# A change to a kernel

A Trainium2 kernel in Tile. Each change is traced through the code before it is run; then its result is given, and at the end why.

## The inputs

From the reference program:

~~~python
D_MODEL = 2048
BATCH = 1
SEQ = 256
DEPTH = 1
RMS_EPS = 1e-6
GLA_HEADS = 4
GLA_DK = D_MODEL // 2 // GLA_HEADS
GLA_DV = D_MODEL // GLA_HEADS
GLA_QK = GLA_HEADS * GLA_DK
GLA_V = GLA_HEADS * GLA_DV
GLA_GATE_RANK = 16
GLA_TAU = 16.0
GLA_CHUNK = 64
DSA_HEADS = 16
DSA_HEAD_DIM = 128
DSA_W = DSA_HEADS * DSA_HEAD_DIM
IDX_HEADS = 8
IDX_DIM = 64
IDX_TOPK_MAX = 256
DSA_QBLOCK = 64
ROPE_THETA = 500000.0
ROPE_FRACTION = 4
D_FF = -(-8 * D_MODEL // (3 * 256)) * 256
N_MOD = 6
IN_SPLITS = (GLA_QK, GLA_QK, GLA_V, GLA_V, GLA_GATE_RANK,
             DSA_W, DSA_W, DSA_W,
             IDX_HEADS * IDX_DIM, IDX_DIM, IDX_HEADS,
             D_MODEL, D_MODEL)
IN_WIDTH = sum(IN_SPLITS)
kernel_name = "hybrid_gla_dsa_gated_merge_adaln"
_drawn_inputs = setup_inputs
def setup_inputs(seed: int = 0) -> dict:
    key = jax.random.key(seed)
    ks = jax.random.split(key, 17)
    f32 = jnp.float32
    def dense(k, shape, fan_in):
        return jax.random.normal(k, shape, f32) * (fan_in ** -0.5)
    x = jax.random.normal(ks[0], (BATCH, SEQ, D_MODEL), f32)
    c = jax.random.normal(ks[1], (BATCH, D_MODEL), f32)
    positions = jnp.broadcast_to(jnp.arange(SEQ, dtype=jnp.int32)[None, :], (BATCH, SEQ))
    norm1_gain = 1.0 + 0.02 * jax.random.normal(ks[2], (DEPTH, D_MODEL), f32)
    norm2_gain = 1.0 + 0.02 * jax.random.normal(ks[3], (DEPTH, D_MODEL), f32)
    w_ada = dense(ks[4], (DEPTH, D_MODEL, N_MOD * D_MODEL), D_MODEL)
    b_ada = 0.02 * jax.random.normal(ks[5], (DEPTH, N_MOD * D_MODEL), f32)
    w_in = dense(ks[6], (DEPTH, D_MODEL, IN_WIDTH), D_MODEL)
    gla_gate_up = dense(ks[7], (DEPTH, GLA_GATE_RANK, GLA_QK), GLA_GATE_RANK)
    gla_gate_bias = 0.1 * jax.random.normal(ks[8], (DEPTH, GLA_QK), f32)
    gla_norm_gain = 1.0 + 0.02 * jax.random.normal(ks[9], (DEPTH, GLA_V), f32)
    w_branch_gla = dense(ks[10], (DEPTH, GLA_V, D_MODEL), GLA_V)
    w_branch_dsa = dense(ks[11], (DEPTH, DSA_W, D_MODEL), DSA_W)
    w_merge_out = dense(ks[12], (DEPTH, D_MODEL, D_MODEL), D_MODEL)
    w_ffn_gate_up = dense(ks[13], (DEPTH, D_MODEL, 2 * D_FF), D_MODEL)
    w_ffn_down = dense(ks[14], (DEPTH, D_FF, D_MODEL), D_FF)
    final_norm_gain = 1.0 + 0.02 * jax.random.normal(ks[15], (D_MODEL,), f32)
    return {"x": x, "c": c, "positions": positions,
            "norm1_gain": norm1_gain, "norm2_gain": norm2_gain,
            "w_ada": w_ada, "b_ada": b_ada, "w_in": w_in,
            "gla_gate_up": gla_gate_up, "gla_gate_bias": gla_gate_bias,
            "gla_norm_gain": gla_norm_gain, "w_branch_gla": w_branch_gla,
            "w_branch_dsa": w_branch_dsa, "w_merge_out": w_merge_out,
            "w_ffn_gate_up": w_ffn_gate_up, "w_ffn_down": w_ffn_down,
            "final_norm_gain": final_norm_gain}
def setup_inputs(seed=0):
    import zlib
    import numpy as np
    out = dict(_drawn_inputs(seed))
    spreads = {}
    factors = {'norm2_gain': 4.21, 'gla_gate_bias': 3.529, 'gla_norm_gain': 8.0, 'final_norm_gain': 2.745}
    for name, (base, spread) in spreads.items():
        noise = np.random.default_rng([zlib.crc32(name.encode()), seed]).standard_normal(out[name].shape)
        drawn = base * np.exp(spread * noise) if base else spread * noise
        out[name] = __import__('jax').numpy.asarray(drawn.astype(out[name].dtype))
    for name, factor in factors.items():
        out[name] = (out[name] * factor).astype(out[name].dtype)
    return out
~~~

## The kernel

This version passes the check below. Parts that the changes do not touch are left out, as marked.

~~~python
from collections import deque
from contextlib import ExitStack
import concourse.bass as bass
import concourse.tile as tile
from concourse import mybir
F32 = mybir.dt.float32
F32R = mybir.dt.float32r
I32 = mybir.dt.int32
AF = mybir.ActivationFunctionType
ALU = mybir.AluOpType
AX = mybir.AxisListType
PSUM = bass.MemoryType.PSUM
D = 2048
S = 256
KT = D // 128
DFF = 5632
EPS = 1e-6
C_Q, C_V, C_R, C_LR = 0, 2048, 4096, 6144
C_DQ, C_DK, C_DV, C_IDX, C_GA, C_GB = 6160, 8208, 10256, 12304, 12888, 14936
SMALL = (16, 8, 4, 2, 1)
RAW_BUFS = 3
EARLY_RAWS = 3
HL_BUFS = 4
AHEAD = 2
INIT_KTS = (4, 4, 4, 4)
ADA_DONE = 8
ADA_LEAD = (0, 2, 4)
MID = 2
NORM_STEPS = "p 01 11 p p 20 21 30 31"
NORM_DONE = "0000 1233 3333 4557 7777 7777"
SLOT = 3.6
ORDER = "d0 a0 a1 d1 a2 a3 d2 y0 y1 d3 y2 y3"
FF_PARTS = ((0, 4), (4, 4), (8, 3))
NEG = -1.0e30
FILL = -3.0e38
TAKEN = -3.4e38
TWO_PI_PARTS = (6.0, 0.25, 0.03125, 0.001953125, -1.7817820413768004e-05)
PI = 3.141592653589793
class Mm:
    def __init__(self, w, k0, nk, c0, nc, grp, first, last):
        self.w, self.k0, self.nk, self.c0, self.nc = w, k0, nk, c0, nc
        self.grp, self.first, self.last = grp, first, last
        self.by_token = self.defer = False
        self.home = ()
        self.ahead = AHEAD
class Grp:
    def __init__(self, act, evac, need=None, late=False, cost=0.6):
        self.act, self.evac, self.need, self.late, self.cost, self.ps = act, evac, need, late, cost, None
        self.mid = None
class Lr:
    pass
class Ada:
    def __init__(self, c0, nc, nseg, j0, nj, acc, pre=None):
        self.c0, self.nc, self.nseg, self.j0, self.nj, self.acc, self.pre = c0, nc, nseg, j0, nj, acc, pre
        self.by_seg = False
class Call:
    def __init__(self, fn):
        self.fn = fn
class Thread:
    def __init__(self):
        self.q, self.cur = deque(), None
    def add(self, gen):
        self.q.append(gen)
    def step(self):
        while True:
            if self.cur is None:
                if not self.q:
                    return None
                self.cur = self.q.popleft()
            try:
                return next(self.cur) or 0.0
            except StopIteration:
                self.cur = None
    def drain(self, until=lambda: False):
        while not until():
            if self.step() is None:
                return
def tile_layer(tc, x, c, positions, norm1_gain, norm2_gain, w_ada, b_ada, w_in, gate_up, gate_bias,
               gla_gain, w_gla, w_dsa, w_merge, w_ffn_up, w_ffn_down, final_gain, cst, out):
    nc = tc.nc
    pe, act, dve, pool, sp = nc.tensor, nc.scalar, nc.vector, nc.gpsimd, nc.sync
    with (
        tc.tile_pool(name="const", bufs=1) as cp,
        tc.tile_pool(name="stream", bufs=1) as stp,
        tc.tile_pool(name="big", bufs=1) as bp,
        tc.tile_pool(name="psum", bufs=1, space=PSUM) as pp,
        ExitStack() as late_pools,
        tc.manual_schedule(),
    ):
        early = ExitStack()
        wp = early.enter_context(tc.tile_pool(name="early", bufs=1))
        serial = [0]
        def name(s):
            serial[0] += 1
            return f"{s}_{serial[0]}"
        def psum_main():
            return pp.tile([128, 512], F32, tag="pm", bufs=4, name=name("pm"))
        def psum_aux():
            return pp.tile([128, 512], F32, tag="pa", bufs=3, name=name("pa"))
        def psum_held():
            return pp.tile([128, 512], F32, tag="ph", bufs=1, name=name("ph"))
        def g8(tag, dt=F32, shape=(128, D)):
            return bp.tile(list(shape), dt, tag=tag, bufs=1 if tag in ("gC", "gD") else 2, name=name(tag))
        def parts8(tag):
            return g8(tag, F32R, (128, 8, S))
        def hpair():
            return bp.tile([128, KT, 2, S], F32R, tag="h", bufs=1, name=name("h"))
        def work(tag, bufs, shape, dt=F32):
            return wp.tile(list(shape), dt, tag=tag, bufs=bufs, name=name(tag))
        def t4(tag):
            return work(tag, 4 if tag == "mm" else 1, [128, 2, 512])
        def t2(tag):
            return work(tag, 2, [128, 384])
        cc = cp.tile([128, 528], F32, name="cc")
        act.dma_start(cc, cst)
        ident, mask, invf = cc[:, 0:128], cc[:, 128:512], cc[:, 512:528]
        maskv = mask.rearrange("p (l t i) -> p l t i", l=6, t=2)
        craw = cp.tile([128, 16], F32, name="craw")
        sp.dma_start(craw, c.rearrange("(p j) -> p j", j=16))
        xs = [g8("gB") for _ in range(2)]
        for t in range(2):
            sp.dma_start(xs[t], x[t * 128:(t + 1) * 128, :])
        rows = work("rows", 1, [128, 2, 128])
        rows0, rows1 = rows[:, 0], rows[:, 1]
        act.dma_start(rows0[0:96, :], b_ada.rearrange("(r q) -> r q", q=128))
        act.dma_start(rows0[96:112, :], norm1_gain.rearrange("(r q) -> r q", q=128))
        act.dma_start(rows1[0:16, :], norm2_gain.rearrange("(r q) -> r q", q=128))
        act.dma_start(rows1[16:32, :], gla_gain.rearrange("(r q) -> r q", q=128))
        act.dma_start(rows1[32:40, :], gate_bias.rearrange("(r q) -> r q", q=128))
        posi = cp.tile([128, 2], I32, name="posi")
        act.dma_start(posi, positions.rearrange("(t p) -> p t", p=128), allow_slow_non_contiguous=True)
        ones = cp.tile([128, 128], F32, name="ones")
        pool.memset(ones, 1.0)
        half = cp.tile([128, 2], F32, name="half")
        pool.memset(half, -0.5)
        sc = cp.tile([128, 16], F32, name="sc")
        act.activation(sc, craw, AF.Silu)
        cols = cp.tile([128, 152], F32, name="cols")
        pcol = psum_aux()
        pe.transpose(pcol[:, 0:112], rows0[0:112, :], ident[0:112, 0:112])
        pe.transpose(pcol[:, 112:152], rows1[0:40, :], ident[0:40, 0:40])
        dve.tensor_copy(cols, pcol[:, 0:152])
        b_sh1, b_sc1, b_sh2, b_sc2 = (cols[:, i * 16:i * 16 + 16] for i in (0, 1, 3, 4))
        n1c, n2c, gngc, gbc = cols[:, 96:112], cols[:, 112:128], cols[:, 128:144], cols[:, 144:152]
        mods = cp.tile([128, 4, KT], F32, name="mods")
        A1, B1, A2, B2 = (mods[:, i, :] for i in range(4))
        posf = cp.tile([128, 2], F32, name="posf")
        ang = cp.tile([128, 2, 16], F32, name="ang")
        kf = cp.tile([128, 2, 16], F32, name="kf")
        sin = cp.tile([128, 2, 16], F32, name="sin")
        cos = cp.tile([128, 2, 16], F32, name="cos")
        def rope_tables():
            pool.tensor_copy(posf, posi)
            for t in range(2):
                dve.tensor_scalar_mul(ang[:, t], invf, posf[:, t:t + 1])
            dve.tensor_scalar(kf, ang, 1.0 / (2 * PI), 12582912.0, ALU.mult, ALU.add)
            dve.tensor_scalar_sub(kf, kf, 12582912.0)
            for part in TWO_PI_PARTS:
                dve.scalar_tensor_tensor(ang, kf, -part, ang, ALU.mult, ALU.add)
            dve.tensor_scalar_add(cos, ang, PI / 2)
            dve.tensor_scalar(kf, cos, PI, -2 * PI, ALU.is_gt, ALU.mult)
# ... lines 162 to 166 left out
        def rstd_of(ss, n, k):
            pool.tensor_scalar(ss, ss, 1.0 / n, EPS, ALU.mult, ALU.add)
            pool.tensor_tensor(ss, ss, half[:, 0:k], ALU.pow)
        def mean_of_three(ss):
            pool.tensor_tensor(ss[:, :, 0], ss[:, :, 0], ss[:, :, 1], ALU.add)
            pool.tensor_tensor(ss[:, :, 0], ss[:, :, 0], ss[:, :, 2], ALU.add)
            pool.tensor_scalar(ss[:, :, 0], ss[:, :, 0], 1.0 / D, EPS, ALU.mult, ALU.add)
        def last_rstd(dst, ss, t):
            pool.tensor_scalar(dst, ss[:, t, 3:4], 1.0 / D, ss[:, t, 0:1], ALU.mult, ALU.add)
            pool.tensor_tensor(dst, dst, half[:, 0:1], ALU.pow)
        qa, qb, qc, qn = Thread(), Thread(), Thread(), Thread()
        state = {}
        h1 = hpair()
        def act_h(h):
            return lambda kt: (h[:, kt, 0, :], h[:, kt, 1, :])
        def act_g8(hi, lo):
            return lambda kt: (hi[kt // 8][:, kt % 8, :], lo[kt // 8][:, kt % 8, :])
        items = []
        def add_group(w, c0, ncol, grp, k0=0, nkt=KT, extra=None):
            for k in range(k0, k0 + nkt, 4):
                nk = min(4, k0 + nkt - k)
                items.append(Mm(w, k, nk, c0, ncol, grp, k == k0, k + nk == k0 + nkt))
                if extra:
                    extra()
        def by_token(at):
            items[at].defer = items[at + 1].by_token = True
        def load(it):
            if it.extra:
                raw = work("raw", EARLY_RAWS, [128, D])
            else:
                raw = stp.tile([128, D], F32, tag="raw", bufs=RAW_BUFS, name=name("raw"))
# ... lines 198 to 211 left out
        def pre_ada(it):
            if it.pre:
                it.pre()
            a = it.acc()
            segs = [slice(i, i + 1) for i in range(it.nseg)] if it.by_seg else [slice(0, it.nseg)]
            for g in segs:
                for j in range(it.nj):
# ... lines 219 to 224 left out
        def pre_mm(it, rests_last=False):
            it.hl = []
            if isinstance(it, Lr):
                it.both = (stp.tile([128, 1024], F32R, tag="hi", bufs=HL_BUFS, name=name("hi"))[:, 0:KT * 32]
                           .rearrange("p (k v n) -> p k v n", k=KT, v=2))
                hv, lv, src = it.both[:, :, 0], it.both[:, :, 1], it.raw[:, :, 0:16]
                act.copy(hv, src)
                dve.tensor_sub(lv, src, hv.bitcast(F32))
                yield
                return
# ... lines 235 to 238 left out
            for k in range(0, nk, per):
                src = it.raw[:, k:k + min(per, nk - k)]
                m = src.shape[1]
                if home:
                    hv, lv = (h[:, k:k + m] for h in home)
                else:
                    hv, lv = (stp.tile([128, 1024], F32R, tag=v, bufs=HL_BUFS, name=name(v))[:, 0:m * ncol]
                              .rearrange("p (k n) -> p k n", k=m) for v in ("hi", "lo"))
                act.copy(hv, src)
                it.hl.append((hv, lv))
                rests.append(lambda lv=lv, src=src, hv=hv: dve.tensor_sub(lv, src, hv.bitcast(F32)))
                if not rests_last:
                    rests.pop()()
# ... lines 252 to 255 left out
        def pre(its):
            gens = [(pre_ada if isinstance(it, Ada) else pre_mm)(it) for it in its]
            while gens:
                for g in gens[:]:
                    if next(g, gens) is gens:
                        gens.remove(g)
        def main(it):
            if isinstance(it, Lr):
                ps = psum_main()
                for kt in range(KT):
                    pe.matmul(ps[0:32], it.both[:, kt].rearrange("p v n -> p (v n)"),
                              h1[:, kt].rearrange("p a t -> p (a t)"), start=kt == 0, stop=kt == KT - 1)
                it.evac(ps)
                return
            g = it.grp
            if it.first:
                g.ps = [psum_main() for _ in range(2)]
                g.deferred = []
            parts = [(hv[:, k], lv[:, k]) for hv, lv in it.hl for k in range(hv.shape[1])]
            def products(it, parts, k, t):
                kt = it.k0 + k
                if g.need:
                    g.need(kt, t)
                xh, xl = g.act(kt)
                hv, lv = parts[k]
                o = g.ps[t][:, 0:it.nc]
                a, b = xh[:, t * 128:(t + 1) * 128], xl[:, t * 128:(t + 1) * 128]
                pe.matmul(o, a, hv, start=it.first and k == 0, stop=False)
                pe.matmul(o, a, lv, start=False, stop=False)
                pe.matmul(o, b, hv, start=False, stop=it.last and k == it.nk - 1)
            for k in range(it.nk):
                for t in range(1 if it.defer or it.by_token else 2):
# ... lines 288 to 304 left out
            def loads():
                nonlocal ld
                while ld < len(raws):
                    kind = raws[ld].extra
                    held = sum(it.extra == kind for it in raws[pr:ld])
                    if held >= (EARLY_RAWS if kind else RAW_BUFS):
                        return
                    load(raws[ld])
                    ld += 1
# ... lines 314 to 330 left out
            def pre_steps(**order):
                nonlocal pr, pre_mms
                yield from pre_mm(raws[pr], **order)
                pr += 1
                pre_mms += 1
                loads()
# ... lines 337 to 367 left out
        def first_norm():
            ss = cp.tile([128, 2, 4], F32, name="ss1")
            for t in range(2):
                for n in range(4):
                    junk = psum_main()
                    act.activation(junk, xs[t][:, n * 512:(n + 1) * 512], AF.Square, accum_out=ss[:, t, n:n + 1])
            s1 = cp.tile([128, 2, 2], F32, name="s1")
            pool.tensor_tensor(s1, ss[:, :, 0:2], ss[:, :, 2:4], ALU.add)
            pool.tensor_tensor(s1[:, :, 0], s1[:, :, 0], s1[:, :, 1], ALU.add)
            rstd_of(s1[:, :, 0], D, 2)
            for t in range(2):
                act.mul(xs[t], xs[t], s1[:, t, 0:1])
        def mod_columns(ps, n, A, B, bsc, bsh, gain):
            dve.tensor_tensor(B, ps[:, 0:n], bsh, ALU.add)
            dve.tensor_tensor(A, ps[:, n:2 * n], bsc, ALU.add)
            dve.scalar_tensor_tensor(A, A, 1.0, gain, ALU.add, ALU.mult)
        def modulated(kts, h, A, B, temp, on_act, between=None):
            for kt in kts:
                src = xs[kt // 8][:, (kt % 8) * S:(kt % 8 + 1) * S]
                tmp = temp()
                act.activation(h[:, kt, 0, :], src, AF.Identity, bias=B[:, kt:kt + 1], scale=A[:, kt:kt + 1])
                if on_act:
                    act.activation(tmp, src, AF.Identity, bias=B[:, kt:kt + 1], scale=A[:, kt:kt + 1])
                else:
                    dve.tensor_scalar(tmp, src, A[:, kt:kt + 1], B[:, kt:kt + 1], ALU.mult, ALU.add)
                if between:
                    between(kt)
                dve.tensor_sub(h[:, kt, 1, :], tmp, h[:, kt, 0, :].bitcast(F32))
        adac = bp.tile([128, D], F32, tag="acc", bufs=1, name="acc")
        def column_sums(blocks, dst):
            for i in range(0, len(blocks), 4):
                ps = psum_aux()
                part = blocks[i:i + 4]
                for j, b in enumerate(part):
                    pe.transpose(ps[:, j * 128:(j + 1) * 128], b, ident)
                dve.reduce_sum(dst[:, i:i + len(part)], ps[:, 0:len(part) * 128].rearrange("p (j c) -> p j c", c=128), AX.X)
        def transpose_x():
            pts = {}
            for k in range(0, KT, 2):
                pts[k] = psum_main() if k % 4 else psum_aux()
                for i in range(2):
                    for t in range(2):
                        pe.transpose(pts[k][:, i * S + t * 128:i * S + t * 128 + 128],
                                     xs[t][:, (k + i) * 128:(k + i + 1) * 128], ident)
                for w in sorted(pts):
                    if min(2 * w + 4, KT) <= k + 2:
                        act.copy(xs[w // 8][:, (w % 8) * S:(w % 8 + 2) * S], pts.pop(w))
        def init_columns(s, k0, nk):
            a2 = init_acc(s, nk)
            pc = cp.tile([128, 2 * nk], F32, name=name("pc"))
            column_sums([a2[:, seg, a * 128:(a + 1) * 128] for seg in range(2) for a in range(nk)], pc)
            kk = slice(k0, k0 + nk)
            mod_columns(pc, nk, A1[:, kk], B1[:, kk], b_sc1[:, kk], b_sh1[:, kk], n1c[:, kk])
        def init_modulate(k0, nk, on_act=True, between=None):
            modulated(range(k0, k0 + nk), h1, A1, B1, lambda: work("mod", 2, [128, S]), on_act, between)
        def first_slice():
            split = state["pre_steps"](rests_last=True)
            next(split)
            init_columns(*slices[0])
            init_modulate(*slices[0][1:], False, lambda kt: kt % 2 == 0 and next(split, None))
            next(split, None)
# ... lines 429 to 431 left out
        def init_evac(s, g):
            dst = (qk, vv, rr)[g // 4]
            o = (g % 4) * 512
            def f(ps):
                for t in range(2):
                    d = dst[t][:, o:o + 512]
                    if s == 0:
                        act.copy(d, ps[t])
                    else:
                        dve.tensor_tensor(d, d, ps[t], ALU.add)
            return f
        def init_acc(s, nk):
            w = nk * 128
            a = adac[:, (s % 2) * 1024:(s % 2) * 1024 + 2 * w] if w <= 512 else adac[:, 0:2 * w]
            return a.rearrange("p (s n) -> p s n", s=2)
        def init_ada(s, k0, nk):
            w = nk * 128
            nj = max(1, D // (2 * w))
            nj = 16 // -(-16 // nj)
            a = init_acc(s, nk)
            return [Ada(k0 * 128, w, 2, j0, nj, lambda: a) for j0 in range(0, 16, nj)]
# ... lines 453 to 457 left out
        def first_transposes():
            first_norm()
            transpose_x()
# ... lines 461 to 480 left out
        def init_end():
            nonlocal wp
            early.close()
            wp = late_pools.enter_context(tc.tile_pool(name="work", bufs=1))
            rope_tables()
            state["gup"] = t4("fC")[0:32].rearrange("p a b -> p (a b)")
            for i in range(2):
                act.dma_start(state["gup"][i * 16:(i + 1) * 16], gate_up)
            state["at"] = work("AT", 1, [128, 3, 128])
            state["dg"] = work("dg", 1, [128, 2, 32])
            pool.memset(state["at"], 0.0)
            pool.memset(state["dg"], 0.0)
        items.append(Call(init_end))
        def lr_evac(ps):
            lrT = t2("PT")
            act.copy(lrT[0:32, 0:S], ps[0:32, 0:S])
            dve.tensor_tensor(lrT[0:16, 0:S], lrT[0:16, 0:S], ps[0:16, S:2 * S], ALU.add)
            state["lrT"] = lrT
            state["lr"] = True
            qa.add(gla())
# ... lines 501 to 505 left out
        def gla():
# ... lines 507 to 573 left out
            def small(pg, l, lhs, rhs):
                for kb in range(8):
                    o = pg[(kb % 4) * 32:(kb % 4) * 32 + 32, (l * 2 + kb // 4) * 32:(l * 2 + kb // 4) * 32 + 32]
                    for d in range(2):
                        cs = slice(d * S + kb * 32, d * S + kb * 32 + 32)
                        pe.matmul(o, lhs[:, cs], rhs[:, cs], start=d == 0, stop=d == 1)
            prep(0, pairs[0])
            yield 1.6
            for h in range(4):
                pg = psum_held()
                q_, k_ = qT[:, h * 512:(h + 1) * 512], kT[:, h * 512:(h + 1) * 512]
                for i, pair in enumerate(pairs):
                    if i < 2:
                        pb = psum_aux()
                    for l, s in enumerate(pair):
# ... lines 589 to 597 left out
                        elif s == 32:
                            for bl in range(4):
                                for d in range(2):
                                    o = d * S + bl * 64
                                    p0 = (bl % 2) * 64
                                    c0 = (bl // 2) * 32
                                    pe.matmul(pb[p0:p0 + 32, c0:c0 + 32], w[:, o:o + 32], w[:, o + 32:o + 64], start=d == 0, stop=d == 1)
                        else:
                            small(pg, SMALL.index(s), w, w)
                    if i == 0:
                        act.copy(at[:, 1, :], pb[:, 0:128])
                        act.copy(at[0:64, 0::2, 64:128], pb[0:64, 128:256].rearrange("p (t i) -> p t i", t=2))
                    if i == 1:
                        for p0 in (0, 64):
                            act.copy(at[p0:p0 + 32, 0::2, p0 + 32:p0 + 64], pb[p0:p0 + 32, 0:64].rearrange("p (t i) -> p t i", t=2))
                    if i == 3:
                        small(pg, 5, k_, q_)
                        for l in range(6):
                            dve.copy_predicated(dg, maskv[:, l].bitcast(I32), pg[:, l * 64:(l + 1) * 64].rearrange("p (t i) -> p t i", t=2))
                        for b in range(4):
                            r = slice(b * 32, b * 32 + 32)
                            dve.tensor_copy(at[r, 0::2, r], dg[r])
                        yield 1.4
# ... lines 621 to 623 left out
                    else:
                        prep(h, pairs[i + 1])
                        yield 1.6
                ss = work("ss", 2, [128, 2])
                hs[h] = ss
                vs = [vv[t][:, h * 512:(h + 1) * 512] for t in range(2)]
                po = [psum_aux() for _ in range(2)]
                pe.matmul(po[0], at[:, 0, :], vs[0], start=True, stop=True)
                pe.matmul(po[1], at[:, 1, :], vs[0], start=True, stop=False)
                pe.matmul(po[1], at[:, 2, :], vs[1], start=False, stop=True)
                for t in range(2):
                    r = rr[t][:, h * 512:(h + 1) * 512]
# ... lines 636 to 645 left out
            for h in range(4):
                for i in range(2):
                    ps = psum_aux()
                    for a in range(2):
                        for t in range(2):
                            o = h * 512 + (i * 2 + a) * 128
                            pe.transpose(ps[:, a * S + t * 128:a * S + t * 128 + 128], rr[t][:, o:o + 128], ident)
                    for a in range(2):
                        kt = h * 4 + i * 2 + a
                        g = gngc[:, kt:kt + 1]
                        hi, lo = oa[kt // 8][:, kt % 8, :], oa[2 + kt // 8][:, kt % 8, :]
                        act.mul(hi, ps[:, a * S:(a + 1) * S], g)
                        dve.scalar_tensor_tensor(lo, ps[:, a * S:(a + 1) * S], g, hi.bitcast(F32), ALU.mult, ALU.subtract)
                yield 1.6
            state["gla"] = True
        def scale_o(h):
            for t in range(2):
                r = rr[t][:, h * 512:(h + 1) * 512]
                dve.tensor_scalar_mul(r, r, hs[h][:, t:t + 1])
        def rope(v, nh, dh, rot, step):
            hf = rot // 2
            vt = v.rearrange("p t (h e) -> p t h e", e=dh)
            a, b = vt[:, :, :, 0:hf], vt[:, :, :, hf:rot]
            co, si = (w[:, :, ::step].unsqueeze(2).to_broadcast([128, 2, nh, hf]) for w in (cos, sin))
            tmp = work("rp", 1, [128, 2, 128])
            u, w = (tmp[:, i, 0:2 * nh * hf].rearrange("p (t h e) -> p t h e", t=2, h=nh) for i in range(2))
            pool.tensor_tensor(u, a, si, ALU.mult)
            pool.tensor_tensor(w, b, si, ALU.mult)
            pool.tensor_tensor(a, a, co, ALU.mult)
            pool.tensor_tensor(a, a, w, ALU.subtract)
            pool.tensor_tensor(b, b, co, ALU.mult)
            pool.tensor_tensor(b, b, u, ALU.add)
        ikw = cp.tile([128, 2, 72], F32, name="ikw")
        bias = cp.tile([128, 384], F32, name="bias")
        BT = ((0, 128), (128, 384))
        def idx_evac(g):
            def f(ps):
                if g == 0:
                    state["iq"] = t4("tm")
                iq = state["iq"]
                for t in range(2):
                    if g == 0:
                        act.copy(iq[:, t, 0:292], ps[t][:, 0:292])
                    else:
                        act.copy(iq[:, t, 292:512], ps[t][:, 0:220])
                        dve.tensor_copy(ikw[:, t], ps[t][:, 220:292])
                if g == 1:
                    qb.add(idx_transposes())
            return f
        def idx_transposes():
# ... lines 696 to 701 left out
            for i in range(2):
                ps = psum_aux()
                for a in range(2):
                    for t in range(2):
                        pe.transpose(ps[:, a * S + t * 128:a * S + t * 128 + 128],
                                     iq[:, t, (i * 2 + a) * 128:(i * 2 + a + 1) * 128], ident)
                dve.tensor_copy(iqT[:, i * 512:(i + 1) * 512], ps)
            ik2 = t4("mm")
            for t in range(2):
                for a in range(2):
                    pool.tensor_copy(ik2[:, t, a * 64:(a + 1) * 64], ikw[:, t, 0:64])
            yield 1.3
            ps = psum_aux()
            for t in range(2):
                pe.transpose(ps[:, t * 128:(t + 1) * 128], ik2[:, t, 0:128], ident)
            ikT = t2("PT")
            dve.tensor_copy(ikT[:, 0:S], ps[:, 0:S])
# ... lines 719 to 721 left out
        def idx(iqT, ikT):
            for h in range(8):
                ps = psum_aux()
                p0 = (h % 2) * 64
                for t, (a, b) in enumerate(BT):
                    o = (h // 2) * S + t * 128
                    pe.matmul(ps[:, a:b], iqT[p0:p0 + 64, o:o + 128], ikT[p0:p0 + 64, 0:b - a], start=True, stop=True)
                rl = t2("S")
                act.activation(rl[:, 0:384], ps[:, 0:384], AF.Relu, scale=0.125)
                for t, (a, b) in enumerate(BT):
                    w = ikw[:, t, 64 + h:65 + h]
                    if h == 0:
                        dve.tensor_scalar_mul(bias[:, a:b], rl[:, a:b], w)
                    else:
                        dve.scalar_tensor_tensor(bias[:, a:b], rl[:, a:b], w, bias[:, a:b], ALU.mult, ALU.add)
                if h % 2:
                    yield 1.4
            wk = t2("S")
            pool.affine_select(wk[:, 0:128], bias[:, 0:128], [[-1, 128]], ALU.is_ge, FILL, base=0, channel_multiplier=1)
            pool.affine_select(wk[:, 128:384], bias[:, 128:384], [[-1, 256]], ALU.is_ge, FILL, base=128, channel_multiplier=1)
            yield 0.1
            top = work("top", 2, [128, 8])
            for r in range(8):
                for a, b in BT:
                    dve.max(top, wk[:, a:b])
                    dve.match_replace(wk[:, a:b], top, wk[:, a:b], TAKEN)
                if r % 2:
                    yield 2.6
            dve.tensor_scalar(bias, wk[:, 0:384], TAKEN, -1.0, ALU.is_equal, ALU.add)
            dve.tensor_scalar_mul(bias, bias, -NEG)
            pool.affine_select(bias[:, 0:128], bias[:, 0:128], [[-1, 128]], ALU.is_ge, NEG, base=0, channel_multiplier=1)
            pool.affine_select(bias[:, 128:384], bias[:, 128:384], [[-1, 256]], ALU.is_ge, NEG, base=128, channel_multiplier=1)
            state["bias"] = True
            yield 0.8
        for g in range(2):
            add_group(w_in, C_IDX + g * 292, 292, Grp(act_h(h1), idx_evac(g)))
        seg_items = []
        accs = {}
        def seg_start(i):
            def f():
                if i == 0:
                    qa.drain(lambda: "gla" in state)
                elif i < 3:
                    reduce_columns(i - 1)
                accs["t"] = bp.tile([128, D], F32, tag="acc", bufs=1, name=name("acc"))
            return f
        def reduce_columns(i):
            dst, b = ((A2, b_sc2), (B2, b_sh2))[i]
            column_sums([accs["t"][:, a * 128:(a + 1) * 128] for a in range(KT)], dst)
            dve.tensor_tensor(dst, dst, b, ALU.add)
            if i == 0:
                dve.scalar_tensor_tensor(A2, A2, 1.0, n2c, ALU.add, ALU.mult)
        def bcast_row(tag, row):
            t = g8(tag)
            act.dma_start(t, row.unsqueeze(0).to_broadcast([128, D]))
            return t
        def reduce_rows(dst, n):
            o = slice(n * 512, (n + 1) * 512)
            ps = psum_aux()
            pe.matmul(ps, ones, accs["t"][:, o], start=True, stop=True)
            dve.tensor_tensor(dst[:, o], dst[:, o], ps, ALU.add)
        for i, seg in enumerate((4, 3, 2, 5)):
            for j in range(16):
                seg_items.append(Ada(seg * D, D, 1, j, 1, lambda: accs["t"].unsqueeze(1), seg_start(i) if j == 0 else None))
        every = [0]
        def spread(limit):
            def f():
                every[0] += 2
                if every[0] >= 3 and len(seg_items) > limit:
                    every[0] -= 3
                    items.append(seg_items.pop(0))
            return f
        heads = {}
        done_heads = [0]
        ob = {}
        def qk_evac(which, g):
            def f(ps):
                qb.drain()
                tm = t4("tm")
                for t in range(2):
                    if which == 0:
                        act.mul(tm[:, t], ps[t], 128 ** -0.5)
                    else:
                        dve.tensor_copy(tm[:, t], ps[t])
                qb.add(qk_transposes(which, g, tm))
            return f
        def qk_transposes(which, g, tm):
            rope(tm, 4, 128, 32, 1)
            yield 0.2
            yield 0.2
            qc.drain(lambda: done_heads[0] >= g * 4)
            dst = t4("fB" if which else "fA").rearrange("p a b -> p (a b)")
            heads[g, which] = dst
            for i in range(2):
                ps = psum_aux()
                for a in range(2):
                    for t in range(2):
                        pe.transpose(ps[:, a * S + t * 128:a * S + t * 128 + 128],
                                     tm[:, t, (i * 2 + a) * 128:(i * 2 + a + 1) * 128], ident)
                (act.copy if i else dve.tensor_copy)(dst[:, i * 512:(i + 1) * 512], ps)
                yield 0.4
        def v_evac(g):
            def f(ps):
                qc.drain(lambda: done_heads[0] >= g * 4)
                qa.drain(lambda: "z" in state)
                v = t4("fC")
                for t in range(2):
                    (act.copy if t else dve.tensor_copy)(v[:, t], ps[t])
                heads[g, 2] = v
                qc.add(attend(g))
            return f
        def attend(g):
            if g > 0:
                qa.drain(lambda: "gla" in state)
            ob[g] = g8(("gD", "gC", "gr", "gr")[g], F32R, (128, 4, 2, S))
            qb.drain(lambda: (g, 1) in heads and (g, 0) in heads)
            q, k, v = (heads.pop((g, i)) for i in range(3))
            pt = st = None
            for h in range(6):
                nst = npt = None
                if h < 4:
                    ps = psum_aux()
                    for t, (a, b) in enumerate(BT):
                        o = h * S + t * 128
                        pe.matmul(ps[:, a:b], q[:, o:o + 128], k[:, h * S:h * S + b - a], start=True, stop=True)
                    nst = t2("S")
                    dve.tensor_tensor(nst[:, 0:384], ps[:, 0:384], bias, ALU.add)
                    mx = work("mx", 2, [128, 2])
                    sm = work("sm", 2, [128, 2])
                    for t, (a, b) in enumerate(BT):
                        dve.reduce_max(mx[:, t:t + 1], nst[:, a:b], AX.X, negate=True)
                    for t, (a, b) in enumerate(BT):
                        act.activation(nst[:, a:b], nst[:, a:b], AF.Exp, bias=mx[:, t:t + 1], accum_out=sm[:, t:t + 1])
                if st is not None:
                    pq = psum_aux()
                    for i in range(3):
                        pe.transpose(pq[:, i * 128:(i + 1) * 128], st[:, i * 128:(i + 1) * 128], ident)
                    npt = t2("PT")
                    act.copy(npt[:, 0:384], pq[:, 0:384])
                if h < 4:
                    yield 1.3
# ... lines 863 to 865 left out
                if pt is not None:
                    po = psum_aux()
                    hh = h - 2
                    pe.matmul(po[:, 0:S], v[:, 0, hh * 128:(hh + 1) * 128], pt[:, 0:256], start=True, stop=False)
                    pe.matmul(po[:, 128:S], v[:, 1, hh * 128:(hh + 1) * 128], pt[:, 256:384], start=False, stop=True)
                    hi, lo = ob[g][:, hh, 0, :], ob[g][:, hh, 1, :]
                    act.copy(hi, po[:, 0:S])
                    dve.tensor_sub(lo, po[:, 0:S], hi.bitcast(F32))
                    done_heads[0] += 1
                st, pt = nst, npt
                yield 1.1
        def dsa_groups(g):
            ex = spread(16) if g >= 2 else None
            for which, c0 in ((0, C_DQ), (1, C_DK)):
                add_group(w_in, c0 + g * 512, 512, Grp(act_h(h1), qk_evac(which, g)), extra=ex)
            add_group(w_in, C_DV + g * 512, 512, Grp(act_h(h1), v_evac(g)), extra=ex)
        mm = {}
        mT = {}
        def gate_a_evac(n):
            def f(ps):
                mm[n] = t4("mm")
                for t in range(2):
                    act.activation(mm[n][:, t], ps[t], AF.Sigmoid)
            return f
        def y_a_evac(n):
            def f(ps):
                for t in range(2):
                    dve.tensor_tensor(mm[n][:, t], mm[n][:, t], ps[t], ALU.mult)
            return f
        def gate_b_evac(n):
            def f(ps):
                state["sg"] = t4(("fA", "fB")[n % 2])
                for t in range(2):
                    act.activation(state["sg"][:, t], ps[t], AF.Sigmoid)
            return f
        def y_b_evac(n):
            def f(ps):
                sg = state["sg"]
                for t in range(2):
                    dve.tensor_tensor(sg[:, t], sg[:, t], ps[t], ALU.mult)
                    dve.tensor_tensor(mm[n][:, t], mm[n][:, t], sg[:, t], ALU.add)
                qb.add(m_transposes(n))
            return f
        def split_transposes(src, kt0, dst):
            for i in range(2):
                ps = psum_aux()
                for a in range(2):
                    for t in range(2):
                        pe.transpose(ps[:, a * S + t * 128:a * S + t * 128 + 128],
                                     src[:, t, (i * 2 + a) * 128:(i * 2 + a + 1) * 128], ident)
                kt = kt0 + i * 2
                hi = dst[kt // 8][:, kt % 8:kt % 8 + 2, :].rearrange("p a t -> p (a t)")
                lo = dst[2 + kt // 8][:, kt % 8:kt % 8 + 2, :].rearrange("p a t -> p (a t)")
                act.copy(hi, ps)
                dve.tensor_sub(lo, ps, hi.bitcast(F32))
                yield 0.7
        def m_transposes(n):
            if n == 0:
                for i in range(4):
                    mT[i] = parts8("gA" if i < 2 else "gB")
            yield
            for cost in split_transposes(mm[n], n * 4, mT):
                state["mT"] = state.get("mT", 0) + 2
                yield cost
        act_oa = lambda kt: (oa[kt // 8][:, kt % 8, :], oa[2 + kt // 8][:, kt % 8, :])
        act_ob = lambda kt: (ob[kt // 4][:, kt % 4, 0, :], ob[kt // 4][:, kt % 4, 1, :])
        act_m = lambda kt: (mT[kt // 8][:, kt % 8, :], mT[2 + kt // 8][:, kt % 8, :])
        def gate_a_groups(n):
            add_group(w_in, C_GA + n * 512, 512, Grp(act_h(h1), gate_a_evac(n)))
        def y_a_groups(n):
            add_group(w_gla, n * 512, 512, Grp(act_oa, y_a_evac(n), lambda kt, t: qa.drain()), extra=spread(16))
        for kind, n in ORDER.split():
            {"d": dsa_groups, "a": gate_a_groups, "y": y_a_groups}[kind](int(n))
        for n in range(4):
            add_group(w_in, C_GB + n * 512, 512, Grp(act_h(h1), gate_b_evac(n)), extra=spread(16))
            add_group(w_dsa, n * 512, 512, Grp(act_ob, y_b_evac(n), lambda kt, t: qc.drain()), extra=spread(16))
        x1 = [None, None]
        late = {}
        def merge_start():
            for t in range(2):
                x1[t] = g8(("gC", "gD")[t])
                act.dma_start(x1[t], x[t * 128:(t + 1) * 128, :])
            late["h2"] = hpair()
            late["g1"] = bcast_row("gr", b_ada[2 * D:3 * D])
            late["g1_done"] = 0
            qb.add(g1_rows())
        items.append(Call(merge_start))
        ss2 = cp.tile([128, 2, 4], F32, name="ss2")
        def merge_token(n, t, ps):
            o = x1[t][:, n * 512:(n + 1) * 512]
            tmp = late["tmp"][:, t]
            dve.tensor_tensor(tmp, late["g1"][:, n * 512:(n + 1) * 512], ps[t], ALU.mult)
            dve.tensor_tensor(o, o, tmp, ALU.add)
            act.activation(ps[t], o, AF.Square, accum_out=ss2[:, t, n:n + 1])
        def merge_evac(n):
            def f(ps):
                if n == 3:
                    qn.step()
                    return
                qb.drain(lambda: late["g1_done"] > n)
                late["tmp"] = t4("fC")
                for t in range(2):
                    merge_token(n, t, ps)
                if n == 2:
                    mean_of_three(ss2)
            return f
        def merge_mid(ps):
            qb.drain()
            late["tmp"] = t4("fC")
            late["normed"] = -1
            qn.add(second_norm(ps))
            qn.step()
        def g1_rows():
            for n in range(4):
                reduce_rows(late["g1"], n)
                late["g1_done"] = n + 1
                yield 0.7
        def need_m(kt, t):
            if kt >= 12:
                qb.drain(lambda: state.get("mT", 0) > kt)
        for n in range(4):
            add_group(w_merge, n * 512, 512, Grp(act_m, merge_evac(n), need_m))
        by_token(-2)
        items[-1].grp.mid = merge_mid
        def second_norm(last):
            h2 = late["h2"]
            xn = [t4("mm") for n in range(4)]
            tmps = [t4(f) for f in ("fA", "fB")]
            s2 = cp.tile([128, 2], F32, name="s2")
            def rstd(t):
                last_rstd(s2[:, t:t + 1], ss2, t)
            def scale(n, t):
                dve.tensor_scalar_mul(xn[n][:, t], x1[t][:, n * 512:(n + 1) * 512], s2[:, t:t + 1])
            def transposes(n, t):
                ps = psum_aux()
                for a in range(4):
                    pe.transpose(ps[:, a * 128:(a + 1) * 128], xn[n][:, t, a * 128:(a + 1) * 128], ident)
                return ps
            def modulate(n, t, ps, a0, na):
                tmp = tmps[t][:, n % 2]
                for a in range(a0, a0 + na):
                    kt = n * 4 + a
                    src, dst = ps[:, a * 128:(a + 1) * 128], tmp[:, a * 128:(a + 1) * 128]
                    if t:
                        dve.tensor_scalar(dst, src, A2[:, kt:kt + 1], B2[:, kt:kt + 1], ALU.mult, ALU.add)
                    else:
                        act.activation(dst, src, AF.Identity, bias=B2[:, kt:kt + 1], scale=A2[:, kt:kt + 1])
                hi, lo = (h2[:, n * 4 + a0:n * 4 + a0 + na, v, t * 128:(t + 1) * 128] for v in range(2))
                tv = tmp.rearrange("p (a t) -> p a t", a=4)[:, a0:a0 + na]
                act.copy(hi, tv)
                return lambda: dve.tensor_sub(lo, tv, hi.bitcast(F32))
            merge_token(3, 0, last)
            rstd(0)
            scale(0, 0)
            ps = transposes(0, 0)
            scale(1, 0)
            ps1 = transposes(1, 0)
            split = state["pre_steps"]()
# ... lines 1024 to 1026 left out
            los = [modulate(0, 0, ps, a0, 2) for a0 in (0, 2)]
            lo = modulate(1, 0, ps1, 0, 4)
            yield
            los[0]()
            merge_token(3, 1, last)
            los[1]()
            rstd(1)
            lo()
            late["normed"] = 1
            yield
            split = state["pre_steps"]()
            lo = None
            done = 0
            todo = NORM_STEPS.split()
            steps = [(int(a[0]), int(a[1])) for a in todo if a != "p"]
            scale(*steps[0])
            for a in todo:
                if a == "p":
                    next(split, None)
                    continue
                n, t = steps[done]
                done += 1
                if done < 6:
                    scale(*steps[done])
                nlo = modulate(n, t, transposes(n, t), 0, 4)
                if lo:
                    lo()
                    late["normed"] = done
                    yield
                lo = nlo
            lo()
            late["normed"] = 7
            yield
        def need_h2(kt, t):
            n, k = divmod(kt, 4)
            qn.drain(lambda: late["normed"] >= int(NORM_DONE.split()[2 * t + n if n < 2 else n + 2][k]))
        act_h2 = lambda kt: (late["h2"][:, kt, 0, :], late["h2"][:, kt, 1, :])
        ff = {}
        def up_evac(which, n, kt0):
            def f(ps):
                if which == 0:
                    ff["a"] = t4(("fA", "fB")[n % 2])
                    for t in range(2):
                        act.activation(ff["a"][:, t], ps[t], AF.Silu)
                else:
                    a = ff["a"]
                    for t in range(2):
                        dve.tensor_tensor(a[:, t], a[:, t], ps[t], ALU.mult)
                    qb.add(ff_transposes(a, kt0))
            return f
        def ff_transposes(a, kt0):
            if kt0 == 0:
                late["act"] = [parts8("gA" if i < 2 else "gB") for i in range(4)]
                late["ready"] = 0
            yield
            for cost in split_transposes(a, kt0, late["act"]):
                late["ready"] += 2
                yield cost
        act_ff = lambda kt: (late["act"][kt // 8][:, kt % 8, :], late["act"][2 + kt // 8][:, kt % 8, :])
        def free_acc():
            qb.drain(lambda: late["g1_done"] > 3)
            return bp.tile([128, D], F32R, tag="acc", bufs=1, name=name("acc"))
        def g2_start():
            late["g2"] = bcast_row("gr", b_ada[5 * D:6 * D])
            late["fg"] = g8("gr")
            act.dma_start(late["fg"], final_gain.unsqueeze(0).to_broadcast([128, D]))
        def g2_rows():
            for n in range(4):
                reduce_rows(late["g2"], n)
                late["g2_done"] = n + 1
                yield 0.7
        def down_token(n, t, ps, last):
            c = slice(n * 512, (n + 1) * 512)
            o = x1[t][:, c]
            tmp = late["tmp"][:, t]
            dve.tensor_tensor(tmp, late["g2"][:, c], ps[t], ALU.mult)
            dve.tensor_tensor(o, o, tmp, ALU.add)
            if last:
                act.activation(ps[t], o, AF.Square, accum_out=ss3[:, t, n:n + 1])
                if n < 3:
                    pool.tensor_tensor(o, o, late["fg"][:, c], ALU.mult)
        s3 = cp.tile([128, 2], F32, name="s3")
        def final_token(t):
            s = s3[:, t:t + 1]
            last_rstd(s, ss3, t)
            for n, eng in enumerate((act.mul, dve.tensor_scalar_mul, act.mul, None)):
                c = slice(n * 512, (n + 1) * 512)
                o = x1[t][:, c]
                if eng:
                    eng(o, o, s)
                else:
                    dve.scalar_tensor_tensor(o, o, s, late["fg"][:, c], ALU.mult, ALU.mult)
                if n % 2:
                    c = slice((n - 1) * 512, (n + 1) * 512)
                    sp.dma_start(out[t * 128:(t + 1) * 128, c], x1[t][:, c])
        def down_evac(n, last):
            def f(ps):
                qb.drain(lambda: late["g2_done"] > n)
                late["tmp"] = t4("fC")
                for t in range(2):
                    down_token(n, t, ps, last)
                    if last and n == 3:
                        final_token(t)
                if last and n == 2:
                    mean_of_three(ss3)
            return f
        late["g2_done"] = 0
        ss3 = cp.tile([128, 2, 4], F32, name="ss3")
        for p, (g0, ng) in enumerate(FF_PARTS):
# ... lines 1136 to 1148 left out
            def need(kt, t, k0=g0 * 4, top=ng * 4 - 4):
                if kt - k0 >= top:
                    qb.drain(lambda: late["ready"] > kt - k0)
# ... lines 1152 to 1169 left out
_INS = [("x", (S, D)), ("c", (D,)), ("positions", (S,)), ("norm1_gain", (D,)), ("norm2_gain", (D,)),
# ... lines 1171 to 1173 left out
def kernel(**inputs):
    import numpy as _np
    import concourse.bacc as _bacc
    from concourse.bass_utils import run_bass_kernel_spmd as _run
    nc = _bacc.Bacc("TRN2", target_bir_lowering=False, num_devices=1)
    given = [(n, _np.ascontiguousarray(inputs[n]).reshape(s)) for n, s in _INS] + [("constants", constants())]
    arrays, args = {}, []
    for n, a in given:
        arrays[f"in_{n}_dram"] = a
        args.append(nc.dram_tensor(f"in_{n}_dram", a.shape, mybir.dt.from_np(a.dtype), kind="ExternalInput").ap())
    args.append(nc.dram_tensor("out_0_dram", (S, D), F32, kind="ExternalOutput").ap())
# ... lines 1185 to 1189 left out
~~~

## The check

Each version is built for the chip and then run in the instruction-level simulator with its race detector on. The run must end, and the outputs must be finite and agree with the reference within bounds. A version can fail by a data race, a semaphore race, a deadlock, NaN or inf, wrong values, a read of memory that it has not written, or a refusal by the build. The simulator fills memory that was never written with NaN and refuses most reads of bytes that still belong to an earlier tile. Tile gives a tile its slot at its first write; tiles of one tag take their slots in the order in which the code first writes them, while other ready work may be reordered; a deadlock over slots is found when the kernel is built.

## Change 1, to the kernel above

~~~diff
--- before.py
+++ after.py
@@ -131,6 +131,8 @@
         act.dma_start(posi, positions.rearrange("(t p) -> p t", p=128), allow_slow_non_contiguous=True)
         ones = cp.tile([128, 128], F32, name="ones")
         pool.memset(ones, 1.0)
+        ones_r = cp.tile([128, 128], F32R, name="ones_r")
+        pool.tensor_copy(ones_r, ones)
         half = cp.tile([128, 2], F32, name="half")
         pool.memset(half, -0.5)
         sc = cp.tile([128, 16], F32, name="sc")
@@ -775,11 +777,18 @@
             t = g8(tag)
             act.dma_start(t, row.unsqueeze(0).to_broadcast([128, D]))
             return t
-        def reduce_rows(dst, n):
-            o = slice(n * 512, (n + 1) * 512)
-            ps = psum_aux()
-            pe.matmul(ps, ones, accs["t"][:, o], start=True, stop=True)
-            dve.tensor_tensor(dst[:, o], dst[:, o], ps, ALU.add)
+        def reduce_rows(dst, done):
+            for n in range(4):
+                o = slice(n * 512, (n + 1) * 512)
+                hv, lv = (stp.tile([128, 1024], F32R, tag=v, bufs=HL_BUFS, name=name(v))[:, 0:512] for v in ("hi", "lo"))
+                act.copy(hv, accs["t"][:, o])
+                dve.tensor_sub(lv, accs["t"][:, o], hv.bitcast(F32))
+                yield 0.7
+                ps = psum_aux()
+                pe.matmul(ps, ones_r, hv, start=True, stop=False)
+                pe.matmul(ps, ones_r, lv, start=False, stop=True)
+                dve.tensor_tensor(dst[:, o], dst[:, o], ps, ALU.add)
+                late[done] = n + 1
         for i, seg in enumerate((4, 3, 2, 5)):
             for j in range(16):
                 seg_items.append(Ada(seg * D, D, 1, j, 1, lambda: accs["t"].unsqueeze(1), seg_start(i) if j == 0 else None))
@@ -809,6 +818,7 @@
             rope(tm, 4, 128, 32, 1)
             yield 0.2
             yield 0.2
+            yield 0.1
             qc.drain(lambda: done_heads[0] >= g * 4)
             dst = t4("fB" if which else "fA").rearrange("p a b -> p (a b)")
             heads[g, which] = dst
@@ -924,6 +934,7 @@
                 for i in range(4):
                     mT[i] = parts8("gA" if i < 2 else "gB")
             yield
+            yield
             for cost in split_transposes(mm[n], n * 4, mT):
                 state["mT"] = state.get("mT", 0) + 2
                 yield cost
@@ -976,10 +987,7 @@
             qn.add(second_norm(ps))
             qn.step()
         def g1_rows():
-            for n in range(4):
-                reduce_rows(late["g1"], n)
-                late["g1_done"] = n + 1
-                yield 0.7
+            yield from reduce_rows(late["g1"], "g1_done")
         def need_m(kt, t):
             if kt >= 12:
                 qb.drain(lambda: state.get("mT", 0) > kt)
@@ -1091,10 +1099,7 @@
             late["fg"] = g8("gr")
             act.dma_start(late["fg"], final_gain.unsqueeze(0).to_broadcast([128, D]))
         def g2_rows():
-            for n in range(4):
-                reduce_rows(late["g2"], n)
-                late["g2_done"] = n + 1
-                yield 0.7
+            yield from reduce_rows(late["g2"], "g2_done")
         def down_token(n, t, ps, last):
             c = slice(n * 512, (n + 1) * 512)
             o = x1[t][:, c]
~~~

### Trace

1. Hunks in order.
 - `ones_r`: new const tile, F32R, 512 bytes per partition, written once by `pool.tensor_copy`.
 - `reduce_rows` becomes a generator. Per n it takes one "hi" and one "lo" tile from `stp` (`HL_BUFS` = 4), splits a 512-column slice of `accs["t"]`, yields 0.7, runs two F32R matmuls into one `psum_aux` bank, adds into `dst` and sets `late[done]`.
 - `qk_transposes` gains `yield 0.1`.
 - `m_transposes` gains a bare `yield`.
 - `g1_rows` and `g2_rows` delegate with keys "g1_done" and "g2_done".

2. `ones_r`. `pool.memset(ones, 1.0)` and then `pool.tensor_copy(ones_r, ones)` both sit on GpSimd. The Trainium skill warns that consecutive Pool instructions do not order different cores. Each core copies the same 16 partitions it filled, and Tile tracks the tile dependency besides. Both operands are in SBUF, so GpSimd may touch them. The value 1.0 is unchanged by F32R. The only readers are the two new matmuls, far later.

3. Operand legality in `reduce_rows`. `act.copy(hv, accs["t"][:, o])` goes from F32 to F32R and `dve.tensor_sub(lv, ..., hv.bitcast(F32))` writes F32R. This is the pair used in `pre_mm`: `act.copy(hv, src)` and `dve.tensor_sub(lv, src, hv.bitcast(F32))`. The stationary operand `ones_r` is [128,128], the moving one is [128,512], and the output is [128,512] fp32, one 2 KiB bank. Both matmul operands have type F32R. The slice `[:, 0:512]` of a 1024-wide tile is in bounds and fully written before it is read.

4. Accumulation. `start=True, stop=False` is followed directly on TensorE by `start=False, stop=True`, into a bank owned by that `psum_aux` tile. No other group starts in that bank between them. The sum is ones·(hi+lo), with hi+lo recovering the fp32 sum up to rounding of the remainder. Every row of `ps` receives the column sum, as with the former fp32 product. Values stay within the kernel's usual split accuracy.

5. Which `accs["t"]` is read? The lookup runs when the step runs, before the yield. For g1 it must still be the third segment's tile (seg 2). `free_acc` holds back the next use of the slot with `qb.drain(lambda: late["g1_done"] > 3)`. The flag becomes 4 only after the n=3 copy and subtraction were emitted, so the last reader of the old tile precedes any new "acc" tile in the code. For g2 the accumulator is seg 5's; the line that queues `g2_rows` is left out, but the reads now occur no later than before relative to that start.

6. Flag trips. First trip: step 1 emits the n=0 split and yields. Step 2 emits the n=0 matmuls and add, sets the flag to 1, emits the n=1 split and yields. Step 4 sets 3 and splits n=3. Step 5 sets 4 and the generator ends. `merge_evac(0)` drains until `g1_done > 0`, at most two steps; `down_evac(3)` drains until `g2_done > 3`. The flag is set after `dve.tensor_tensor(dst[:, o], ...)`, so a reader of slice n is emitted after its writer.

7. The end of the generator. The old version ended each n with a yield after setting the flag; the new one raises StopIteration right after setting 4. `Thread.step` then sets `cur` to None and loops: it either returns None or starts the next generator up to its first yield. `drain` stops on None, with the flag already 4. The next generator could be an `ff_transposes`, whose first step at most allocates `late["act"]` and resets `late["ready"]`. That is the step any later slot would take first in the same queue order. No work is lost.

8. Bare yields. `next(self.cur) or 0.0` turns None into 0.0, which `drain` does not confuse with the end. `attend` drains until `(g, 1) in heads and (g, 0) in heads`, so `yield 0.1` cannot leave a head unread. For `m_transposes`, `need_m` drains for kt >= 12; kt < 12 needs n = 0..2. Eight `Mm` items (gate_b 3 and y_b 3) lie between `y_b_evac(2)` and the merge. `qb` is first-in first-out, so reaching n=3's counts at kt 12 also implies the earlier ones ran. For kt 0 to 11 the margin is those eight slots, against one zero-cost step more per generator.

9. Slots of "hi" and "lo". A 512-column item with nk=4 uses tiles of 1024, two k per tile: two hi and two lo. Four slots hold two such items. Can `act.copy(hv, ...)` wait for a slot whose readers stand later on TensorE than the reduce matmuls? That would be a deadlock, because a drain lets a split and its matmuls be emitted with no item between.

10. Test with drains. `merge_evac(n)` and `down_evac(n)` run after the last products of the current item were emitted, so its two hi tiles have all their readers ahead on TensorE. If `AHEAD = 2` counts the current item, only the next item's two tiles are outstanding, leaving two slots; each trip needs one and its own matmuls free it. Four trips then rotate without a cycle. If two further whole items are already split there, all four slots are held and the copy could not proceed. The counting lines are in `run`, which is left out.

11. `merge_mid` drains too: `qb.drain()` runs within the by-token pair, the last two merge items. Are g1 rows still pending then? `merge_evac(2)` forced `g1_done > 2`, and its last step already emitted the n=3 split, four items before the end. Only the n=3 matmuls and add could remain, and these take no new hi tile. But could that pending n=3 tile itself block the pair? The ordinary slots after each of those items finish it earlier in all likelihood, since 0.7 is small against 3.6.

12. `psum_aux` has three buffers; each reduce trip takes one, released by the DVE add emitted directly after its matmuls. No `psum_aux` tile is held across the yield. Const growth is 512 bytes; the total cannot be formed from the printed code.

13. Weighing. Values, flags, accumulation and tile lifetimes close on printed lines. The riskiest new access is the hi/lo allocation inside `reduce_rows`. It closes if the ordinary look-ahead of `AHEAD = 2` items, two tiles each, includes the current item, which matches `HL_BUFS = 4`; in that case a free slot exists after an item's products. The remaining danger is a slot deadlock found at build. The forecast is a pass, with deadlock as the alternative.

Verdict before the run: it passes the check (chance of passing: 64 in 100).

### Result

The version was refused by the build.

~~~text
ValueError: Not enough space for pool "work" with 41 kb per partition, max_allocated=0 in MemoryType.SB. There was 40.84375 kb per partition left
  Pool allocated at kernel.py:486
  line 1191, in kernel: tile_layer(tc, *args)
  line 83, in tile_layer: tc.tile_pool(name="const", bufs=1) as cp,
~~~

## Trying a fix

The build refuses pool "work": it needs 41 kb per partition and 40.84375 kb is left. The printed tags make up the 41: `t4` tags 16 + 4·4 kb, `t2` tags 6, AT 1.5, dg 0.25, rp 1, and four pairs of small tiles at 32 bytes each, 0.25. The shortfall is 0.15625 kb, 160 bytes. `ones_r = cp.tile([128, 128], F32R, name="ones_r")` adds 512 bytes to "const"; without it 41.34375 kb would remain. The const line in the traceback only opens the contexts. A repair has to give back at least 160 bytes. The two const tiles hold the same 1.0, and no printed line but the copy still reads `ones`, so one F32R tile can serve both names, while shrinking "work" would touch live buffers.

~~~diff
--- before.py
+++ after.py
@@ -130,8 +130,7 @@
         posi = cp.tile([128, 2], I32, name="posi")
         act.dma_start(posi, positions.rearrange("(t p) -> p t", p=128), allow_slow_non_contiguous=True)
-        ones = cp.tile([128, 128], F32, name="ones")
-        pool.memset(ones, 1.0)
         ones_r = cp.tile([128, 128], F32R, name="ones_r")
-        pool.tensor_copy(ones_r, ones)
+        dve.tensor_scalar(ones_r, ident, 0.0, 1.0, ALU.mult, ALU.add)
+        ones = ones_r[:, :].bitcast(F32)
         half = cp.tile([128, 2], F32, name="half")
         pool.memset(half, -0.5)
~~~

"const" returns to its former size, leaving 41.34375 kb for the 41 kb of "work". `ident` is finite, so 0.0 times it plus 1.0 is exactly 1.0, written as F32R by VectorE as the low parts are, and any left-out reader of `ones` gets an F32 view. The operation waits only for the `cc` load. The main risk is the slot question of trace steps 9 to 11: a reduce copy may wait for a "hi" slot whose readers follow on TensorE. A pass is somewhat likelier. Chance of passing: 62 in 100.

The patched version deadlocked.

~~~text
DeadlockException: Deadlock detected!
Tile hi_1447_8611 (needed by I-8613, InstTensorCopy from kernel.py::783) is waiting for a slot of tag 'hi' of pool 'stream' (bufs=4); all of that tag's slots are held by hi_1436_8560, hi_1438_8564, hi_1442_8601, hi_1444_8605.
Tile raw_1462_8672 (needed by I-8673, InstDMACopy from kernel.py::212) is waiting for a slot of tag 'raw' of pool 'stream' (bufs=3); all of that tag's slots are held by raw_1434_8527, raw_1440_8568, raw_1446_8609.
If the tiles on a line above must be live at the same time, raise bufs= for their tag or give some of them another tag.
  line 1189, in kernel: with tile.TileContext(nc) as tc:
~~~

### A second try, on top of the first

The first fault is gone: "work" now fits, and the slot deadlock that it hid shows, as feared in steps 9 and 10. `act.copy(hv, accs["t"][:, o])` needs hi_1447, but hi_1436, hi_1438, hi_1442 and hi_1444 hold all four slots: likely two items split ahead. Their products follow the reduce matmuls on TensorE, and those matmuls wait for the copy, so nothing frees a slot; the raw line likely follows from this. The fault is the allocation from "hi" and "lo" in `reduce_rows`. A repair needs storage with no later reader ahead of it. Another `stream` tag would cost 4 kb with 0.34375 kb spare. Tag "tm" holds exactly two 512-column halves, and its printed users, `idx_evac` and `qk_evac`, are finished by the merge.

~~~diff
--- before.py
+++ after.py
@@ -780,5 +780,6 @@
             for n in range(4):
                 o = slice(n * 512, (n + 1) * 512)
-                hv, lv = (stp.tile([128, 1024], F32R, tag=v, bufs=HL_BUFS, name=name(v))[:, 0:512] for v in ("hi", "lo"))
+                hl = work("tm", 1, [128, 2, 512], F32R)
+                hv, lv = hl[:, 0], hl[:, 1]
                 act.copy(hv, accs["t"][:, o])
                 dve.tensor_sub(lv, accs["t"][:, o], hv.bitcast(F32))
~~~

Each trip takes the single "tm" slot, and the matmuls that free it are emitted before the next trip's copy, so the wait no longer depends on a streamed item. The tile has the size of the other "tm" tiles, so no space is added, and tags with mixed dtypes already occur under "gr". What remains is a left-out user of "tm" that stays live through the merge or the FFN, or a fault in the added yields that the deadlock hid. A pass is likelier. Chance of passing: 80 in 100.

The patched version passed the check.

The run confirms both repairs together, in the simulator and not on a chip; the "tm" move alone was never run. The patch cures the space and slot faults and keeps the split. With one "tm" buffer it gives up overlap: the next trip's copy waits for the previous trip's matmuls. That no left-out line holds "tm" across a reduction was assumed beforehand. The `ones` alias has no remaining printed reader.

## Why change 1 failed

Space: pools that are open together share the bytes of one partition. The SBUF page of the Trainium skill gives about 208 KiB usable. "work" is opened late, in `init_end`, after `early.close()`, so it meets what "const", "stream" and "big" have left. Before the change, 352 bytes of spare room protected it.

Slots: where `tc.manual_schedule()` keeps each engine's written order, as here, a copy must not need a slot whose holders are read, on the same engine, only after the matmuls that consume the copy. Tile gives the slot at the first write and finds the cycle when the kernel is built. Before the change, `reduce_rows` took no "hi" or "lo" tile: its one matmul read `accs["t"]` directly, so the streamed items alone shared the four slots. In "tm", each holder's readers are emitted before the next trip's copy.

On a chip. The build refuses this version, so no program exists and nothing reaches a chip.

The trace in hindsight. Step 12 went wrong: "Const growth is 512 bytes; the total cannot be formed from the printed code." It nearly can. With small tiles rounded up to 32 bytes, "big" is 104 KiB, "stream" 56 KiB, the printed "const" tiles, `ones_r` included, 7 KiB and the printed "work" tags 41 KiB. That is 208 KiB in all, with no margin against the page's ≈208. The last 160 bytes are not accounted for by this sum, but a zero margin should have made refusal the leading forecast. Step 2 checked who writes `ones_r` and never its space.

Step 10 named the case in which the copy could not proceed, and the first try's run then met a deadlock with all four "hi" slots held. Step 13 rested its forecast on `AHEAD = 2` counting the current item, which no printed line settles. The four held slots in the first try's run speak against that reading: likely two whole items were split beyond the one whose products had been emitted, which is the other case of step 10.

To carry over. When a change adds even a 512-byte constant tile to a kernel whose pools nearly fill SBUF, add up every SBUF pool that is open together in bytes per partition, including a pool opened late, against the ≈208 KiB usable. A sum that lands on the limit should be forecast as a refusal. When a helper borrows slots from a look-ahead stream, check that its copy can get a slot with the look-ahead full.
